# A change to a kernel

A Trainium2 kernel in raw Bass for eight cores. Each change is traced through the code before it is run; then its result is given, and at the end why.

## The inputs

From the reference program:

~~~python
D_MODEL = 1024
BATCH = 8
SEQ = 4096
DEPTH = 4
DEC_BATCH = 32
DEC_SEQ = 32
PAST_LEN = 4096
CHUNK = 64
N_MIXERS = 3
EXPAND = 2
D_INNER = EXPAND * D_MODEL
POOL_WINDOWS = (2, 4, 8, 16)
N_POOL_GROUPS = len(POOL_WINDOWS)
POOL_GROUP = D_INNER // N_POOL_GROUPS
POOL_HIST = max(POOL_WINDOWS) - 1
CONV_WIDTH = 31
CONV_HIST = CONV_WIDTH - 1
SGU_CHUNK = 128
SGU_HEADS = 4
SGU_HEAD_DIM = D_INNER // SGU_HEADS
RMS_EPS = 1e-6
LN_EPS = 1e-5
N_POOL = (DEPTH + 2) // 3
N_CONV = (DEPTH + 1) // 3
N_SGU = DEPTH // 3
kernel_name = 'hybrid_pool_conv_sgu_streaming_step'
def setup_inputs(seed: int = 0) -> dict:
    key = jax.random.key(seed)
    ks = jax.random.split(key, 24)
    nrm = jax.random.normal
    f32 = jnp.float32
    D, E = D_MODEL, D_INNER
    return {
        'x_prompt': nrm(ks[0], (BATCH, SEQ, D), f32),
        'x_sample': nrm(ks[1], (DEC_BATCH, DEC_SEQ, D), f32),
        'state_pool': nrm(ks[2], (N_POOL, DEC_BATCH, POOL_HIST, E), f32),
        'state_conv': 0.5 * nrm(ks[3], (N_CONV, DEC_BATCH, CONV_HIST, E), f32),
        'norm_g': 1.0 + 0.02 * nrm(ks[4], (DEPTH, D), f32),
        'pool_in_w': nrm(ks[5], (N_POOL, D, 2 * E), f32) * D ** -0.5,
        'pool_w': nrm(ks[6], (N_POOL, N_POOL_GROUPS, POOL_GROUP, POOL_GROUP), f32) * POOL_GROUP ** -0.5,
        'pool_scale': 1.0 + 0.02 * nrm(ks[7], (N_POOL, E), f32),
        'pool_out_w': nrm(ks[8], (N_POOL, E, D), f32) * E ** -0.5,
        'conv_in_w': nrm(ks[9], (N_CONV, D, 3 * E), f32) * D ** -0.5,
        'conv_w': nrm(ks[10], (N_CONV, CONV_WIDTH, E), f32) * CONV_WIDTH ** -0.5,
        'conv_b': 0.02 * nrm(ks[11], (N_CONV, E), f32),
        'conv_norm_g': 1.0 + 0.02 * nrm(ks[12], (N_CONV, E), f32),
        'conv_norm_b': 0.02 * nrm(ks[13], (N_CONV, E), f32),
        'conv_out_w': nrm(ks[14], (N_CONV, E, D), f32) * E ** -0.5,
        'sgu_in_w': nrm(ks[15], (N_SGU, D, 3 * E), f32) * D ** -0.5,
        'sgu_norm_g': 1.0 + 0.02 * nrm(ks[16], (N_SGU, E), f32),
        'sgu_norm_b': 0.02 * nrm(ks[17], (N_SGU, E), f32),
        'sgu_w': nrm(ks[18], (N_SGU, SGU_HEADS, SGU_CHUNK, SGU_CHUNK), f32) * SGU_CHUNK ** -0.5,
        'sgu_b': 1.0 + 0.02 * nrm(ks[19], (N_SGU, SGU_HEADS, SGU_CHUNK), f32),
        'sgu_out_w': nrm(ks[20], (N_SGU, E, D), f32) * E ** -0.5,
        'final_g': 1.0 + 0.02 * nrm(ks[21], (D,), f32),
    }
~~~

## The kernel

This version passes the check below. Parts that the changes do not touch are left out, as marked.

~~~python
import numpy as np
from contextlib import ExitStack
import concourse.bass as bass
import concourse.mybir as mybir
from concourse.bass_utils import run_bass_kernel_spmd
F32 = mybir.dt.float32
BF16 = mybir.dt.bfloat16
ALU = mybir.AluOpType
AF = mybir.ActivationFunctionType
D = 1024
E = 2048
SEQ = 4096
NCORE = 8
NSAMP = 4
SLEN = 32
NTOK = SEQ + NSAMP * SLEN
T = 384
NG = NTOK // T
LASTG = NG - 1
NTOT = 4 * NG
PROMPT_LAST = 256
RMS_EPS = 1e-6
LN_EPS = 1e-5
POOL_WINDOWS = (2, 4, 8, 16)
CPAD = 31
AGW = PROMPT_LAST + NSAMP * (CPAD + SLEN)
ASCW = CPAD + SEQ + NSAMP * (CPAD + SLEN)
ASW = AGW + 7
SEQN = 31 + T
SEGS = 31 + SLEN
SEQS0 = 31 + PROMPT_LAST
SEQSW = SEQS0 + NSAMP * SEGS
NRES = 16
NRING = 5
NSEQ = 3
NAGB = 3
NASH = 3
NWD = 3
NYM = 18
NBIG = 22
NXR = 5
NZP = 5
NGL = 2
NCAST = 8
NSTAGE = 3
NSTC = 4
P_NORMG = 0
P_FINALG = P_NORMG + 32
P_PSCALE = P_FINALG + 8
P_CONVW = P_PSCALE + 32
P_CONVB = P_CONVW + 512
P_CONVNG = P_CONVB + 16
P_CONVNB = P_CONVNG + 16
P_SGG = P_CONVNB + 16
P_SGB = P_SGG + 16
NPAR = P_SGB + 16
B_RATIO = 0
B_IDENT = B_RATIO + 64
NBC = B_IDENT + 32
B_BSB = NBC
B_MASK = B_BSB + 512
B_SGG = B_MASK + 128
B_SGB = B_SGG + 2048
NBCD = B_SGB + 2048
PIECE = 256
FIRST_RING = ((1, 4), (1, 5), (1, 6), (1, 7))
def chunk_names():
    out = []
    def pool(j):
        for gq in range(4):
            out.extend([("wg", j, gq), ("wt", j, gq, 0), ("wt", j, gq, 1)])
        out.extend(("pz", j, c) for c in range(8))
        out.extend(("po", j, m) for m in range(8))
        out.extend(("pu", j, c) for c in range(8))
# ... lines 75 to 85 left out
CHUNKS = chunk_names()
CHUNK = {name: i for i, name in enumerate(CHUNKS)}
NCH = len(CHUNKS)
STAGED = [c for gq in range(4) for c in (("wg", 0, gq), ("wt", 0, gq, 0), ("wt", 0, gq, 1))]
STAGED += [("pz", 0, c) for c in range(8)]
CASTS = [("po", 0, m) for m in range(8)]
# ... lines 92 to 97 left out
CASTNO = {name: i for i, name in enumerate(CASTS)}
def layer(n):
    return n // NG
def group(n):
    return n % NG
# ... lines 103 to 119 left out
RESIDENT = [
# ... lines 121 to 125 left out
def resident_before(l, name):
    return next(c for c in RESIDENT[l - 1] if resident_slot(c) == resident_slot(name))
def stages():
# ... lines 129 to 141 left out
    def outs(n, ms):
        for m in ms:
            yield ("out", n, m)
            yield ("add", n, m)
            if m > 0:
                yield ("store", n, m - 1)
# ... lines 148 to 180 left out
    def cast(n, i):
        for k in casts.get((layer(n), group(n), i), []):
            yield ("cast", n, k)
    def pool(n):
        l, g = layer(n), group(n)
        for ct in range(16):
# ... lines 187 to 234 left out
    ZSTEP = {9: (0, 3), 10: (3, 6), 11: (6, 9), 12: (9, 12), 13: (12, 16)}
    CENTRE = {4: (0, 2), 5: (2, 7), 6: (7, 12), 7: (12, 16)}
    def behind(what, n, s, lag):
        m, ct = (n, s - lag) if s >= lag else (n - 1, s + 16 - lag)
        if layer(m) == 1:
            yield (what, m, ct)
    def normed(n, s):
        if layer(n) != 1:
            return
        if s == 4:
            yield ("mean_out", n, 0)
        if s in CENTRE:
            for j in range(*CENTRE[s]):
                yield ("centre", n, j)
        if s - 1 in CENTRE:
            for j in range(*CENTRE[s - 1]):
                yield ("var", n, j)
        if s == 8:
            yield ("rstd", n, 0)
        if s in ZSTEP:
            for ct in range(*ZSTEP[s]):
                yield ("z", n, ct)
                yield ("swish", n, ct)
    def conv(n):
        g = group(n)
        for s in range(16):
            yield from behind("c16", n, s, 5)
            yield ("gl", n, s)
            yield ("a", n, s)
            yield from behind("taps", n, s, 4)
            yield from behind("wd", n, s, 1)
            yield from behind("get", n, s, 1)
            yield from behind("mean", n, s, 5)
            yield from normed(n - 1, s)
            yield from cast(n, s)
            if g == LASTG and s % 2 == 1:
                yield ("swap", n, s // 2)
            if 8 <= s < 12:
                yield ("sqs", n + 1, s - 8)
            if 9 <= s < 13:
                yield ("mss", n + 1, s - 9)
            if s == 12:
                yield ("root", n + 1, 0)
            if s in (14, 15):
                yield from norm(n + 1, s - 14)
            if s == 1 and g > 0:
                yield ("xin", n + 1, 0)
            if g == 0:
                if s == 0:
                    yield ("res", n - 1, 0)
                if s in (1, 2):
                    yield from outs(n - 1, range(4 * s - 4, 4 * s))
                if s == 3:
                    yield ("store", n - 1, 7)
            else:
                if s == 13:
                    yield ("res", n - 1, 0)
                if s == 15:
                    yield from outs(n - 1, (0, 1))
                if s < 3 and g > 1:
                    yield from outs(n - 2, (2 * s + 2, 2 * s + 3))
                if s == 3 and g > 1:
                    yield ("store", n - 2, 7)
    def conv_drain(n):
        for s in range(5):
            yield from behind("c16", n + 1, s, 5)
            if s == 4:
                yield ("vs", n + 1, 0)
            if s < 4:
                yield ("taps", n, 12 + s)
            if s == 0:
                yield ("wd", n, 15)
                yield ("get", n, 15)
            yield from behind("mean", n + 1, s, 5)
            if s < 3:
                yield from outs(n - 1, (2 * s + 2, 2 * s + 3))
        yield ("store", n - 1, 7)
        yield ("mean_out", n, 0)
        yield ("vs", n + 1, 1)
        yield ("vn", n + 1, 0)
        for j in range(8):
            yield ("centre", n, j)
        for j in range(8):
            yield ("var", n, j)
        for j in range(8, 16):
            yield ("centre", n, j)
        yield ("vs", n + 1, 2)
        yield ("vn", n + 1, 1)
        for j in range(8, 16):
            yield ("var", n, j)
        yield ("rstd", n, 0)
        yield ("res", n, 0)
        for ct in range(16):
            yield ("z", n, ct)
            yield ("swish", n, ct)
        yield ("bias", n, 0)
    FOLDSTEP = {2: 0, 5: 1, 8: 2, 11: 3}
# ... lines 332 to 350 left out
        for ct in range(16):
# ... lines 352 to 392 left out
def ring_chunks(what, n, i):
    if what == "fold":
        return [("wg", n, i), ("wt", n, i, 0), ("wt", n, i, 1)]
    if what == "out":
        return [(("po", 0, i), ("co", i), ("so", i), ("po", 1, i))[layer(n)]]
    if what == "z" and layer(n) == 1 and i % 2 == 0:
        return [("cz", i // 2)]
    if what == "z" and layer(n) == 2 and i % 2 == 0:
        return [("sz", i // 2)]
    if what == "us":
        return [("pu", 0 if layer(n) == 0 else 1, i)]
    return []
def ring_plan():
    order, place = [], {}
    for what, n, i in stages():
        for r, name in enumerate(ring_chunks(what, n, i)):
            place[(what, n, i, r)] = len(order)
            order.append(name)
    return order, place
class Marks:
    def __init__(self, known):
        self.known = known
        self.count = {}
        self.table = {}
    def up(self, name, *key):
        self.count[name] = self.count.get(name, 0) + 1
        self.table[key] = self.count[name]
        return 1
    def dma(self, name, *key):
        self.count[name] = self.count.get(name, 0) + 16
        self.table[key] = self.count[name]
        return 16
    def at(self, *key):
        return self.known[key] if self.known else 1
    def note(self, key, value):
        self.table[key] = value
class Waiter:
    def __init__(self, engine):
        self.engine = engine
        self.seen = {}
    def wait_ge(self, sem, value):
        if self.seen.get(id(sem), 0) < value:
            self.seen[id(sem)] = value
            self.engine.wait_ge(sem, value)
class Banks:
    def __init__(self):
        self.turn = 0
        self.holder = {}
    def next(self):
        b = self.turn
        self.turn = (b + 1) % 6
        return b
    def take(self, key, bank):
        before = self.holder.get(bank)
        self.holder[bank] = key
        return before
def emptied_by_act(key):
    if key[0] in ("v", "z", "gl", "vq", "vhist", "us", "ms", "fin", "mean", "var"):
        return True
    return key[0] == "ss" and key[-1] == 3
def build_once(known):
    nc = bass.Bass("TRN2", target_bir_lowering=False)
    C = Marks(known)
    ring_order, ring_place = ring_plan()
    def dram(name, shape, dt, kind):
        return nc.dram_tensor(name, shape, dt, kind=kind).ap()
# ... lines 459 to 473 left out
    def sb(name, shape, dt):
        return es.enter_context(nc.sbuf_tensor(name, shape, dt))
    def semaphore(name):
        return es.enter_context(nc.semaphore(name))
    ps = es.enter_context(nc.psum_tensor("ps", [128, 4096], F32))
# ... lines 479 to 482 left out
    ym = sb("ym", [128, NYM, T], BF16)
    xr = sb("xr", [128, NXR, T], F32)
    rs = sb("rs", [128, T], F32)
    par = sb("par", [128, NPAR], F32)
# ... lines 487 to 489 left out
    ones_e = sb("ones_e", [128, 128], BF16)
    ones_1 = sb("ones_1", [128, 128], BF16)
    epsb = sb("epsb", [128, 2], F32)
    RW = (212863 - 12 - (NRES + NRING) * 4096 - 12288 - 12352 - NYM * 768 - NXR * 1536 - 1536 - 32
          - (NPAR + NBC) * 4 - 2048 - 768 - 8) // 128 * 32
    R = sb("scratch", [128, RW], F32)
    RB = R[:, :].bitcast(BF16)
    def rf(off, n):
        assert off % 4 == 0 and off // 4 + n <= RW, (off, n, RW)
        return R[:, off // 4:off // 4 + n]
    def rb(off, n):
        assert off % 2 == 0 and off // 2 + n <= 2 * RW, (off, n, RW)
        return RB[:, off // 2:off // 2 + n]
# ... lines 503 to 506 left out
    rsl = rf(o_free, T)
    meanb = rf(o_free + 1536, T)
    o_t16 = o_free + 3072
    t16 = [rb(o_t16 + i * 768, T) for i in range(2)]
    o_ash = o_t16 + 1536
    ash = [rb(o_ash + b * 8 * ASW, 4 * ASW).rearrange("p (g t) -> p g t", g=4) for b in range(NASH)]
    o_agb = o_ash + NASH * 8 * ASW
# ... lines 514 to 516 left out
    o_cso = o_wdt + NWD * 2048
    o_sqs = o_cso + 1200 + NSTC * 496
    sqs = [rb(o_sqs + i * 768, T) for i in range(2)]
    cso = [rf(o_cso + i * 600, 150) for i in range(2)]
    stc = [rf(o_cso + 1200 + i * 496, NSAMP * CPAD) for i in range(NSTC)]
    spat = rf(0, 16 * T).rearrange("p (c t) -> p c t", t=T)
    bt = rf(24576, 2048).rearrange("p (c t) -> p c t", t=128)
# ... lines 524 to 535 left out
    vhist = [rf(o, 960).rearrange("p (c s r) -> p c s r", c=16, s=NSAMP) for o in (16768, 28672)]
# ... lines 537 to 546 left out
    tile_full = semaphore("tile_full")
    act_done = semaphore("act_done")
    dve_done = semaphore("dve_done")
    pool_done = semaphore("pool_done")
    const_in = [semaphore("const_in%d" % i) for i in range(4)]
    stage_in = [semaphore("stage_in%d" % i) for i in range(NSTAGE)]
    ring_in = [semaphore("ring_in%d" % i) for i in range(NRING)]
    resident_in = [semaphore("resident_in%d" % i) for i in range(NRES)]
    x_in = [semaphore("x_in%d" % i) for i in range(2)]
    xr_in = [semaphore("xr_in%d" % i) for i in range(NXR)]
    x_out = [semaphore("x_out%d" % i) for i in range(NXR)]
    xr8_in = semaphore("xr8_in")
    y_out = semaphore("y_out")
    a_out = [semaphore("a_out%d" % i) for i in range(NAGB)]
    ash_in = [semaphore("ash_in%d" % i) for i in range(NASH)]
    pad_out = semaphore("pad_out")
    stconv_in = [semaphore("stconv_in%d" % i) for i in range(NSTC)]
    conv_state_out = [semaphore("conv_state_out%d" % i) for i in range(2)]
    pool_state_in = semaphore("pool_state_in")
    pool_state_out = semaphore("pool_state_out")
    bias_in = semaphore("bias_in")
    affine_in = semaphore("affine_in")
    vn_out = [semaphore("vn_out%d" % i) for i in range(2)]
    cast_done = [semaphore("cast_done%d" % i) for i in range(NCAST)]
    def hk(n, k, c0=0, w=T):
        o = ((n % 2) * 8 + k) * T + c0
        return hb[:, o:o + w]
    def ymt(n, ct):
        if layer(n) in (0, 3):
            return ym2[:, ct, :] if n % 2 else ym[:, ct, :]
        return ym[:, (NRES * n + ct) % NYM, :]
    def bigt(n, ct):
        return big[(16 * n + ct) % NBIG]
    def bank(b, n, c0=0, p0=0, p1=128):
        return ps[p0:p1, b * 512 + c0:b * 512 + c0 + n]
    def bank_of(*key):
        return C.known[("bank",) + key] if C.known else 0
    def ring_slot(i):
        return NRES + i % NRING
    def gate_factor(n, ct):
        return zs[ct % 3] if layer(n) == 1 else zs[(16 * n + ct) % NZP]
    def glu_factor(ct):
        return zs[3 + ct % NGL]
    def x_source(l):
        return xT if l == 0 else xs[l - 1]
    def xr_slot(n, m):
        return (8 * n + m) % NXR
    def gate_done(n, ct):
        return ("ym", n, ct)
    blk = es.enter_context(nc.Block())
    @blk.tensor
    def _(e):
        pe = Waiter(e)
        B = Banks()
        def claim(key, b=None):
            b = B.next() if b is None else b
            C.note(("bank",) + key, b)
            old = B.take(key, b)
            if old is not None:
                if emptied_by_act(old):
                    pe.wait_ge(act_done, C.at("free", *old))
                else:
                    pe.wait_ge(dve_done, C.at("free", *old))
            return b
        def full(inst, *key):
            inst.then_inc(tile_full, C.up("tile_full", "full", *key))
        def ring_ready(i):
            if i < 12:
                pe.wait_ge(act_done, C.at("converted", i))
            else:
                pe.wait_ge(ring_in[i % NRING], C.at("ring_in", i))
        def ring_used(i):
            C.note(("ring_used", i), C.count["tile_full"])
        def resident_ready(name):
            if name[0] == "pv":
                pe.wait_ge(dve_done, C.at("free", "fold", name[1], name[2] // 2, 7))
            elif name[0] == "pz" and name[1] == 0:
                pe.wait_ge(act_done, C.at("converted", 12 + name[2]))
            else:
                pe.wait_ge(resident_in[resident_slot(name)], C.at("resident_in", name))
        def project(n, key, slot, m2):
            b = claim(key)
            for k in range(8):
                pe.wait_ge(dve_done, C.at("h", n, k))
                inst = e.matmul(bank(b, T), lhsT=slots[:, slot, k * 256 + m2 * 128:k * 256 + m2 * 128 + 128],
                                rhs=hk(n, k), start=(k == 0), stop=(k == 7))
            full(inst, *key)
            C.note(("h_last", n), C.count["tile_full"])
        def by_resident(n, key, name, m2):
            resident_ready(name)
            project(n, key, resident_slot(name), m2)
            C.note(("used", name), C.count["tile_full"])
        pe.wait_ge(pool_done, C.at("consts"))
        for what, n, i in stages():
            if what == "fold":
# ... lines 642 to 681 left out
                C.note(("full", "ms", n), C.count["tile_full"])
# ... lines 683 to 711 left out
            elif what == "out":
# ... lines 713 to 716 left out
                for k in range(16):
                    if layer(n) in (0, 3):
                        pe.wait_ge(dve_done, C.at(*gate_done(n, k)))
                    else:
                        pe.wait_ge(pool_done, C.at(*gate_done(n, k)))
                    inst = e.matmul(bank(b, T), lhsT=slots[:, ring_slot(r), k * 128:(k + 1) * 128],
                                    rhs=ymt(n, k), start=(k == 0), stop=(k == 15))
                full(inst, *key)
                ring_used(r)
            elif what == "taps":
# ... lines 727 to 730 left out
                b = claim(key)
                pe.wait_ge(ash_in[b2], C.at("ash_in", n, i))
                pe.wait_ge(pool_done, C.at("wd", n, i))
                for k in range(8):
                    for gq in range(4):
                        inst = e.matmul(bank(b, w, 0, 32 * gq, 32 * gq + 32),
                                        lhsT=wdt[w2][:, (gq * 8 + k) * 32:(gq * 8 + k) * 32 + 32],
                                        rhs=ash[b2][:, gq, k:k + w], start=(k == 0), stop=(k == 7))
                full(inst, *key)
            elif what == "mean":
                if i == 0:
                    claim(("mean", n), 6)
                pe.wait_ge(act_done, C.at("c16", n, i))
                inst = e.matmul(bank(6, T), lhsT=ones_e[:, :], rhs=t16[i % 2], start=(i == 0), stop=(i == 15))
                full(inst, "mean_step", n, i)
            elif what == "var":
                if i == 0:
                    claim(("var", n), 7)
                pe.wait_ge(act_done, C.at("sq16", n, i))
                inst = e.matmul(bank(7, T), lhsT=ones_e[:, :], rhs=ymt(n, i), start=(i == 0), stop=(i == 15))
                full(inst, "var_step", n, i)
            elif what == "vs":
                for q in range(4):
                    key = ("vq", n, i, q)
                    b = claim(key)
                    for c2 in range(2):
                        name = ("sv", 2 * q + c2)
                        resident_ready(name)
                        for k in range(8):
                            pe.wait_ge(dve_done, C.at("h", n, k))
                            inst = e.matmul(bank(b, 256, 256 * c2), lhsT=hk(n, k, 128 * i, 128),
                                            rhs=slots[:, resident_slot(name), k * 256:(k + 1) * 256],
# ... lines 763 to 766 left out
            elif what == "bias":
                key = (what, n)
                b = claim(key)
                pe.wait_ge(dve_done, C.at("wm"))
                for hd in range(4):
                    inst = e.matmul(bank(b, 128, 128 * hd), lhsT=ones_1[:, :], rhs=wm[:, 0, hd, :], start=True, stop=True)
                full(inst, *key)
            elif what == "ss":
                v = 1 if (group(n) == LASTG and i == 2) else 0
                for hd in range(4):
                    key = (what, n, i, hd)
                    b = claim(key)
                    pe.wait_ge(act_done, C.at("vn", n, i))
                    for m in range(4):
                        inst = e.matmul(bank(b, 128, 128 * m),
# ... lines 782 to 784 left out
    def columns(n):
        return slice(group(n) * T, group(n) * T + T)
    def load_rows(eng, e, n):
        if n > 0:
            eng.wait_ge(dve_done, C.at("h", n - 1, 7))
        if layer(n) > 0:
            for m in range(8):
                eng.wait_ge(x_out[xr_slot(n - NG, m)], C.at("x_out", n - NG, m))
        for hf in range(2):
            e.dma_start(out=xin[:, 4 * hf:4 * hf + 4, :],
                        in_=x_source(layer(n))[4 * hf:4 * hf + 4, :, columns(n)].rearrange("k p t -> p k t")).then_inc(
                x_in[hf], 16)
    def by_sample(ap, off, width):
        return ap.rearrange("p (s f) -> p s f", f=SEGS)[:, :, off:off + width]
    def rows_written(eng, n, ct):
        if layer(n) in (0, 3):
            if n == 1:
                eng.wait_ge(act_done, C.at("converted", len(STAGED) - 1))
            elif n == 3 * NG:
                eng.wait_ge(vn_out[0], 16)
                eng.wait_ge(vn_out[1], 16)
            elif n > 1:
                eng.wait_ge(tile_full, C.at("full", "out", n - 2, 7))
        else:
            before = NRES * n + ct - NYM
            eng.wait_ge(tile_full, C.at("full", "out", max(before // 16, NG - 1), 7))
# ... lines 811 to 819 left out
        before = 16 * n + ct - NZP
# ... lines 821 to 829 left out
    def _(e):
        act = Waiter(e)
        def done(inst, *key):
            inst.then_inc(act_done, C.up("act_done", *key))
        fed = 12
        def load_ring(upto):
            nonlocal fed
            while fed < min(upto, len(ring_order)):
                name = ring_order[fed]
                k = CASTNO[name]
                act.wait_ge(cast_done[k % NCAST], C.at("cast", k))
                act.wait_ge(tile_full, C.at("ring_used", fed - NRING))
                s = fed % NRING
                e.dma_start(out=slots[:, ring_slot(fed), :], in_=wq[CHUNK[name]]).then_inc(
                    ring_in[s], C.dma(("ring_in", s), "ring_in", fed))
                fed += 1
        def load_resident(l, name):
            k = CASTNO[name]
            act.wait_ge(cast_done[k % NCAST], C.at("cast", k))
            act.wait_ge(tile_full, C.at("used", resident_before(l, name)))
            s = resident_slot(name)
            e.dma_start(out=slots[:, s, :], in_=wq[CHUNK[name]]).then_inc(
                resident_in[s], C.dma(("resident_in", s), "resident_in", name))
        act.wait_ge(pool_done, C.at("consts"))
        for what, n, i in stages():
# ... lines 855 to 863 left out
                act.wait_ge(tile_full, C.at("full", "vhist", n, i))
# ... lines 865 to 878 left out
                        act.wait_ge(tile_full, C.at("full", "fin", n - 2))
# ... lines 880 to 884 left out
                    act.wait_ge(tile_full, C.at("full", "ms_step", n, i - 1))
                elif n > NG + 1:
                    act.wait_ge(tile_full, C.at("full", "ms_step", n - 1, 3))
# ... lines 888 to 890 left out
                act.wait_ge(tile_full, C.at("full", "ms", n))
# ... lines 892 to 898 left out
                act.wait_ge(tile_full, C.at("full", *key))
# ... lines 900 to 929 left out
            elif what == "gl":
                act.wait_ge(tile_full, C.at("full", *key))
# ... lines 932 to 935 left out
                else:
                    act.wait_ge(dve_done, C.at("ym", NG - 1, 15))
                done(e.activation(out=glu_factor(i), in_=bank(bank_of(*key), T), func=AF.Tanh, scale=0.5), "free", *key)
            elif what == "z":
                act.wait_ge(tile_full, C.at("full", *key))
# ... lines 941 to 943 left out
                act.wait_ge(tile_full, C.at("full", *key))
# ... lines 945 to 953 left out
            elif what == "fin":
                act.wait_ge(tile_full, C.at("full", "fin", n))
                if g > 0:
                    act.wait_ge(dve_done, C.at("y", n - 1, 7))
                done(e.activation(out=rsf, in_=bank(6, T), func=AF.Ln, bias=epsb[:, 0:1], scale=1.0), "free", "fin", n)
                act.wait_ge(act_done, C.at("free", "fin", n))
                done(e.activation(out=rsf, in_=rsf, func=AF.Exp, scale=-0.5), "rsf", n)
            elif what == "c16":
                act.wait_ge(dve_done, C.at("free", "taps", n, i))
                if i >= 2:
                    act.wait_ge(tile_full, C.at("full", "mean_step", n, i - 2))
                elif n > NG:
                    act.wait_ge(tile_full, C.at("full", "mean_step", n - 1, 14 + i))
                done(e.activation(out=t16[i % 2], in_=bigt(n, i), func=AF.Copy), "c16", n, i)
            elif what == "mean_out":
                act.wait_ge(tile_full, C.at("full", "mean_step", n, 15))
                if n > NG:
                    act.wait_ge(dve_done, C.at("centred", n - 1, 15))
                done(e.activation(out=meanb, in_=bank(6, T), func=AF.Copy), "free", "mean", n)
            elif what == "centre":
                act.wait_ge(dve_done, C.at("centred", n, i))
                rows_written(act, n, i)
                done(e.activation(out=ymt(n, i), in_=bigt(n, i), func=AF.Square), "sq16", n, i)
            elif what == "rstd":
                act.wait_ge(tile_full, C.at("full", "var_step", n, 15))
                if n > NG:
                    act.wait_ge(dve_done, C.at("scaled", n - 1, 15))
                done(e.activation(out=rsl, in_=bank(7, T), func=AF.Ln, bias=epsb[:, 1:2], scale=1.0), "free", "var", n)
                act.wait_ge(act_done, C.at("free", "var", n))
                done(e.activation(out=rsl, in_=rsl, func=AF.Exp, scale=-0.5), "rsl", n)
            elif what == "swish":
                act.wait_ge(dve_done, C.at("scaled", n, i))
                done(e.activation(out=bigt(n, i), in_=bigt(n, i), func=AF.Silu, bias=par[:, P_CONVNB + i:P_CONVNB + i + 1],
                                  scale=par[:, P_CONVNG + i:P_CONVNG + i + 1]), "swish", n, i)
            elif what == "vs":
                t = (3 * n + i) % 2
                if n == 2 * NG and i < 2:
                    act.wait_ge(tile_full, C.at("full", "taps", n - 1, 15))
                    for q in range(2):
                        act.wait_ge(conv_state_out[q], C.at("conv_state_out", 14 + q))
                for q in range(4):
                    act.wait_ge(tile_full, C.at("full", "vq", n, i, q))
                    if i >= 2 or n > 2 * NG:
                        before = 3 * n + i - 2
# ... lines 998 to 1001 left out
            elif what == "vn":
# ... lines 1003 to 1008 left out
                act.wait_ge(dve_done, C.at("vnmr", n, i))
                act.wait_ge(act_done, C.at("free", "vq", n, i, 3))
                if i >= 2 or n > 2 * NG:
                    before = 3 * n + i - 2
                    act.wait_ge(tile_full, C.at("full", "ss", before // 3, before % 3, 3))
# ... lines 1014 to 1021 left out
                act.wait_ge(tile_full, C.at("full", *key))
# ... lines 1023 to 1050 left out
    def _(e):
        dve = Waiter(e)
        def done(inst, *key):
            inst.then_inc(dve_done, C.up("dve_done", *key))
        for what, n, i in stages():
# ... lines 1056 to 1076 left out
                    dve.wait_ge(tile_full, C.at("full", *key))
# ... lines 1078 to 1145 left out
                dve.wait_ge(tile_full, C.at("full", *key))
# ... lines 1147 to 1153 left out
                done(e.tensor_tensor(out=dst, in0=bank(bank_of(*key), T), in1=dst, op=ALU.add), "free", *key)
# ... lines 1155 to 1160 left out
            elif what == "a":
                dve.wait_ge(tile_full, C.at("full", *key))
                dve.wait_ge(act_done, C.at("free", "gl", n, i))
                q = (16 * n + i) % NAGB
                before = 16 * n + i - NAGB
# ... lines 1166 to 1191 left out
                    dve.wait_ge(dve_done, C.at("cso2", i))
                    done(e.tensor_scalar(out=cso[i % 2], in0=cso[i % 2], scalar1=0.5, scalar2=None, op0=ALU.mult),
                         "free", *key)
            elif what == "taps":
                dve.wait_ge(tile_full, C.at("full", *key))
                before = 16 * n + i - NBIG
                if before >= 16 * NG:
                    dve.wait_ge(pool_done, C.at("ym", before // 16, before % 16))
                else:
                    dve.wait_ge(pool_state_out, C.at("pool_state_out", 0))
                b, pc = bank_of(*key), P_CONVB + i
                np_ = T if g != LASTG else PROMPT_LAST
                inst = e.tensor_scalar(out=bigt(n, i)[:, 0:np_], in0=bank(b, np_), scalar1=par[:, pc:pc + 1], scalar2=None,
                                       op0=ALU.add)
                if g == LASTG:
                    inst = e.tensor_scalar(out=bigt(n, i)[:, PROMPT_LAST:T].rearrange("p (s f) -> p s f", f=SLEN),
                                           in0=by_sample(bank(b, NSAMP * SEGS, PROMPT_LAST), CPAD, SLEN),
                                           scalar1=par[:, pc:pc + 1], scalar2=None, op0=ALU.add)
                done(inst, "free", *key)
            elif what == "centre":
                dve.wait_ge(act_done, C.at("free", "mean", n))
                done(e.tensor_tensor(out=bigt(n, i), in0=bigt(n, i), in1=meanb, op=ALU.subtract), "centred", n, i)
            elif what == "swish":
                dve.wait_ge(act_done, C.at("rsl", n))
                dve.wait_ge(act_done, C.at("sq16", n, i))
                done(e.tensor_tensor(out=bigt(n, i), in0=bigt(n, i), in1=rsl, op=ALU.mult), "scaled", n, i)
            elif what == "vs":
                t = (3 * n + i) % 2
                before = 3 * n + i - 2
                for q in range(4):
                    dve.wait_ge(act_done, C.at("free", "vq", n, i, q))
                    done(e.bn_stats(out=bst[t][:, 6 * q:6 * q + 6], in_=vraw[t][:, 512 * q:512 * q + 512]), "bst", n, i, q)
                dve.wait_ge(dve_done, C.at("bst", n, i, 3))
# ... lines 1225 to 1232 left out
            elif what == "bias":
                dve.wait_ge(tile_full, C.at("full", "bias", n))
                dve.wait_ge(bias_in, 16)
                dve.wait_ge(pool_done, C.at("ym", 2 * NG - 1, 15))
                b = bank_of("bias", n)
                for c in range(16):
# ... lines 1239 to 1243 left out
            elif what == "ss":
                dve.wait_ge(dve_done, C.at("free", "bias", 2 * NG - 1))
                dve.wait_ge(pool_done, C.at("ym", n - 1, 15))
                for hd in range(3):
                    key = (what, n, i, hd)
                    dve.wait_ge(tile_full, C.at("full", *key))
# ... lines 1250 to 1265 left out
                dve.wait_ge(tile_full, C.at("full", *key))
                dve.wait_ge(act_done, C.at("free", "z", n, i))
                zf = gate_factor(n, i)
                done(e.tensor_tensor(out=zf, in0=bank(bank_of(*key), T), in1=zf, op=ALU.mult), "free", *key)
# ... lines 1270 to 1278 left out
    def _(e):
        pool = Waiter(e)
        def done(inst, *key):
            inst.then_inc(pool_done, C.up("pool_done", *key))
# ... lines 1283 to 1288 left out
        for what, n, i in stages():
# ... lines 1290 to 1292 left out
            elif what == "hist":
                if n == 1:
                    pool.wait_ge(pool_done, C.at("ym", 3 * NG - 1, 15))
                for q in range(NSEQ):
                    e.memset(seq[q][:, 0:31], 0.0)
# ... lines 1298 to 1301 left out
            elif what == "wd":
                w2 = (16 * n + i) % NWD
                before = 16 * n + i - NWD
                if before >= 16 * NG:
                    pool.wait_ge(tile_full, C.at("full", "taps", before // 16, before % 16))
                else:
                    pool.wait_ge(tile_full, C.at("full", "a", NG, 0))
                pool.wait_ge(const_in[0], 16)
                pool.wait_ge(const_in[1], 16)
                wc = par[:, P_CONVW + i * 32:P_CONVW + i * 32 + 32]
                done(e.tensor_tensor(out=wdt[w2].rearrange("p (a b) -> p a b", b=32),
                                     in0=wc.unsqueeze(2).broadcast_to([128, 32, 32]),
                                     in1=bc[:, B_IDENT:B_IDENT + 32].unsqueeze(1).broadcast_to([128, 32, 32]),
                                     op=ALU.mult), "wd", n, i)
            elif what == "swish":
                pool.wait_ge(act_done, C.at("swish", n, i))
                pool.wait_ge(tile_full, C.at("full", "var_step", n, 15))
                done(e.tensor_tensor(out=ymt(n, i), in0=bigt(n, i), in1=gate_factor(n, i), op=ALU.mult), "ym", n, i)
            elif what == "ss":
                pool.wait_ge(act_done, C.at("free", "ss", n, i, 3))
                pool.wait_ge(dve_done, C.at("free", "bias", 2 * NG - 1))
                part = spat[:, 12:16, 128 * i:128 * i + 128]
                if g == LASTG and i == 2:
# ... lines 1325 to 1332 left out
            elif what == "su":
                pool.wait_ge(dve_done, C.at("free", "su", n, i))
                pool.wait_ge(pool_done, C.at("sbias", n, 2))
                rows_written(pool, n, i)
                done(e.tensor_tensor(out=ymt(n, i), in0=spat[:, i, :], in1=gate_factor(n, i), op=ALU.mult), "ym", n, i)
            elif what == "cast":
                c = CHUNK[CASTS[i]]
                if l == 0 and g == 0:
                    pool.wait_ge(act_done, C.at("converted", len(STAGED) - 1))
                elif l == 0:
                    pool.wait_ge(dve_done, C.at("ym", n, (i - 8) % 5 * 3 + 2))
                if i >= NCAST:
                    pool.wait_ge(cast_done[i % NCAST], C.at("cast", i - NCAST))
                e.dma_start(out=wq[c], in_=wst[c]).then_inc(cast_done[i % NCAST],
                                                            C.dma(("cast_done", i % NCAST), "cast", i))
# ... lines 1348 to 1350 left out
        def load_residual(n, m):
            s = xr_slot(n, m)
            before = 8 * n + m - NXR
            if before >= 0:
                sp.wait_ge(x_out[s], C.at("x_out", before // 8, before % 8))
            else:
                sp.wait_ge(dve_done, C.at("wm"))
            e.dma_start(out=xr[:, s, :], in_=x_source(layer(n))[m, :, columns(n)]).then_inc(
                xr_in[s], C.dma(("xr_in", s), "xr_in", n, m))
        for what, n, i in stages():
# ... lines 1361 to 1430 left out
                    sp.wait_ge(tile_full, C.at("full", "taps", before // 16, before % 16))
# ... lines 1432 to 1458 left out
def build_program():
    nc, table = build_once(None)
    return build_once(table)[0]
def _in_chunk(Wm, col0):
    blk = Wm[:, col0:col0 + 256].reshape(8, 128, 256).transpose(1, 0, 2)
    return np.ascontiguousarray(blk).reshape(128, 2048)
def _out_chunk(Wm, m):
    blk = Wm[:, m * 128:(m + 1) * 128].reshape(16, 128, 128).transpose(1, 0, 2)
    return np.ascontiguousarray(blk).reshape(128, 2048)
def _grp_chunk(Wg):
    blk = Wg.reshape(4, 128, 512).transpose(1, 0, 2)
    return np.ascontiguousarray(blk).reshape(128, 2048)
def _turned_chunk(Wm, gq, half):
    blk = Wm[512 * half:512 * half + 512, 512 * gq:512 * gq + 512].T.reshape(4, 128, 512).transpose(1, 0, 2)
    return np.ascontiguousarray(blk).reshape(128, 2048)
# ... lines 1474 to 1476 left out
        kind, at = name[0], name[1:]
# ... lines 1478 to 1487 left out
        elif kind in ("ca", "cg", "cz"):
# ... lines 1489 to 1491 left out
        elif kind in ("su", "sv", "sz"):
# ... lines 1493 to 1497 left out
def _colvec(v, nt):
    return np.asarray(v, np.float32).reshape(nt, 128).T
_PROG = {}
def kernel(x_prompt, x_sample, state_pool, state_conv, norm_g, pool_in_w, pool_w, pool_scale, pool_out_w,
# ... lines 1502 to 1506 left out
    par = np.zeros((128, NPAR), np.float32)
# ... lines 1508 to 1529 left out
    bcin[:, B_IDENT:B_IDENT + 32] = np.tile(0.5 * np.eye(32, dtype=np.float32), (4, 1))
# ... lines 1531 to 1551 left out
    R = res.results
# ... lines 1553 to 1577 left out
~~~

## The check

Each version is built for the chip and then run in the instruction-level simulator with its race detector on. The run must end, and the outputs must be finite and agree with the reference within bounds. A version can fail by a data race, a semaphore race, a deadlock, NaN or inf, wrong values, a read of memory that it has not written, or a refusal by the build. The simulator fills memory that was never written with NaN and refuses most reads of bytes that still belong to an earlier tile.

## Change 1, to the kernel above

~~~diff
--- before.py
+++ after.py
@@ -242,14 +242,17 @@
         if layer(n) != 1:
             return
         if s == 4:
+            yield ("mean", n, 0)
             yield ("mean_out", n, 0)
         if s in CENTRE:
             for j in range(*CENTRE[s]):
                 yield ("centre", n, j)
-        if s - 1 in CENTRE:
-            for j in range(*CENTRE[s - 1]):
-                yield ("var", n, j)
+                if j > 1:
+                    yield ("sqsum", n, j - 1)
+        if s == 7:
+            yield ("sqsum", n, 15)
         if s == 8:
+            yield ("var", n, 0)
             yield ("rstd", n, 0)
         if s in ZSTEP:
             for ct in range(*ZSTEP[s]):
@@ -258,13 +261,11 @@
     def conv(n):
         g = group(n)
         for s in range(16):
-            yield from behind("c16", n, s, 5)
             yield ("gl", n, s)
             yield ("a", n, s)
             yield from behind("taps", n, s, 4)
             yield from behind("wd", n, s, 1)
             yield from behind("get", n, s, 1)
-            yield from behind("mean", n, s, 5)
             yield from normed(n - 1, s)
             yield from cast(n, s)
             if g == LASTG and s % 2 == 1:
@@ -297,7 +298,6 @@
                     yield ("store", n - 2, 7)
     def conv_drain(n):
         for s in range(5):
-            yield from behind("c16", n + 1, s, 5)
             if s == 4:
                 yield ("vs", n + 1, 0)
             if s < 4:
@@ -305,23 +305,23 @@
             if s == 0:
                 yield ("wd", n, 15)
                 yield ("get", n, 15)
-            yield from behind("mean", n + 1, s, 5)
             if s < 3:
                 yield from outs(n - 1, (2 * s + 2, 2 * s + 3))
         yield ("store", n - 1, 7)
+        yield ("mean", n, 0)
         yield ("mean_out", n, 0)
         yield ("vs", n + 1, 1)
         yield ("vn", n + 1, 0)
         for j in range(8):
             yield ("centre", n, j)
         for j in range(8):
-            yield ("var", n, j)
+            yield ("var16", n, j)
         for j in range(8, 16):
             yield ("centre", n, j)
         yield ("vs", n + 1, 2)
         yield ("vn", n + 1, 1)
         for j in range(8, 16):
-            yield ("var", n, j)
+            yield ("var16", n, j)
         yield ("rstd", n, 0)
         yield ("res", n, 0)
         for ct in range(16):
@@ -507,7 +507,7 @@
     rsl = rf(o_free, T)
     meanb = rf(o_free + 1536, T)
     o_t16 = o_free + 3072
-    t16 = [rb(o_t16 + i * 768, T) for i in range(2)]
+    csum = rf(o_t16, T)
     o_ash = o_t16 + 1536
     ash = [rb(o_ash + b * 8 * ASW, 4 * ASW).rearrange("p (g t) -> p g t", g=4) for b in range(NASH)]
     o_agb = o_ash + NASH * 8 * ASW
@@ -517,6 +517,7 @@
     o_cso = o_wdt + NWD * 2048
     o_sqs = o_cso + 1200 + NSTC * 496
     sqs = [rb(o_sqs + i * 768, T) for i in range(2)]
+    sum16 = rb(o_sqs + 1536, T)
     cso = [rf(o_cso + i * 600, 150) for i in range(2)]
     stc = [rf(o_cso + 1200 + i * 496, NSAMP * CPAD) for i in range(NSTC)]
     spat = rf(0, 16 * T).rearrange("p (c t) -> p c t", t=T)
@@ -577,6 +578,9 @@
         return ym[:, (NRES * n + ct) % NYM, :]
     def bigt(n, ct):
         return big[(16 * n + ct) % NBIG]
+    def square32(n, ct):
+        first = (NRES * n + 2 * (ct % 8)) % NYM
+        return ym[:, first:first + 2, :].rearrange("p a t -> p (a t)").bitcast(F32)
     def bank(b, n, c0=0, p0=0, p1=128):
         return ps[p0:p1, b * 512 + c0:b * 512 + c0 + n]
     def bank_of(*key):
@@ -603,7 +607,10 @@
             C.note(("bank",) + key, b)
             old = B.take(key, b)
             if old is not None:
-                if emptied_by_act(old):
+                if old[0] == "taps":
+                    pe.wait_ge(act_done, C.at("free", *old))
+                    pe.wait_ge(dve_done, C.at("summed", *old[1:]))
+                elif emptied_by_act(old):
                     pe.wait_ge(act_done, C.at("free", *old))
                 else:
                     pe.wait_ge(dve_done, C.at("free", *old))
@@ -738,17 +745,19 @@
                                         rhs=ash[b2][:, gq, k:k + w], start=(k == 0), stop=(k == 7))
                 full(inst, *key)
             elif what == "mean":
-                if i == 0:
-                    claim(("mean", n), 6)
-                pe.wait_ge(act_done, C.at("c16", n, i))
-                inst = e.matmul(bank(6, T), lhsT=ones_e[:, :], rhs=t16[i % 2], start=(i == 0), stop=(i == 15))
-                full(inst, "mean_step", n, i)
+                claim(("mean", n), 6)
+                pe.wait_ge(dve_done, C.at("summed", n, 15))
+                full(e.matmul(bank(6, T), lhsT=ones_e[:, :], rhs=sum16, start=True, stop=True), "mean", n)
             elif what == "var":
+                claim(("var", n), 7)
+                pe.wait_ge(dve_done, C.at("sqsum", n, 15))
+                full(e.matmul(bank(7, T), lhsT=ones_e[:, :], rhs=sum16, start=True, stop=True), "var", n)
+            elif what == "var16":
                 if i == 0:
                     claim(("var", n), 7)
-                pe.wait_ge(act_done, C.at("sq16", n, i))
-                inst = e.matmul(bank(7, T), lhsT=ones_e[:, :], rhs=ymt(n, i), start=(i == 0), stop=(i == 15))
-                full(inst, "var_step", n, i)
+                pe.wait_ge(act_done, C.at("square", n, i))
+                full(e.matmul(bank(7, T), lhsT=ones_e[:, :], rhs=ymt(n, i), start=(i == 0), stop=(i == 15)), "var16", n, i)
+                C.note(("full", "var", n), C.count["tile_full"])
             elif what == "vs":
                 for q in range(4):
                     key = ("vq", n, i, q)
@@ -958,24 +967,45 @@
                 done(e.activation(out=rsf, in_=bank(6, T), func=AF.Ln, bias=epsb[:, 0:1], scale=1.0), "free", "fin", n)
                 act.wait_ge(act_done, C.at("free", "fin", n))
                 done(e.activation(out=rsf, in_=rsf, func=AF.Exp, scale=-0.5), "rsf", n)
-            elif what == "c16":
-                act.wait_ge(dve_done, C.at("free", "taps", n, i))
-                if i >= 2:
-                    act.wait_ge(tile_full, C.at("full", "mean_step", n, i - 2))
-                elif n > NG:
-                    act.wait_ge(tile_full, C.at("full", "mean_step", n - 1, 14 + i))
-                done(e.activation(out=t16[i % 2], in_=bigt(n, i), func=AF.Copy), "c16", n, i)
+            elif what == "taps":
+                act.wait_ge(tile_full, C.at("full", *key))
+                before = 16 * n + i - NBIG
+                if before >= 16 * NG:
+                    act.wait_ge(pool_done, C.at("ym", before // 16, before % 16))
+                else:
+                    act.wait_ge(pool_state_out, C.at("pool_state_out", 0))
+                    act.wait_ge(dve_done, C.at("ym", NG - 1, 15))
+                b, pc = bank_of(*key), P_CONVB + i
+                np_ = T if g != LASTG else PROMPT_LAST
+                inst = e.activation(out=bigt(n, i)[:, 0:np_], in_=bank(b, np_), func=AF.Identity,
+                                    bias=par[:, pc:pc + 1], scale=1.0)
+                if g == LASTG:
+                    inst = e.activation(out=bigt(n, i)[:, PROMPT_LAST:T].rearrange("p (s f) -> p s f", f=SLEN),
+                                        in_=by_sample(bank(b, NSAMP * SEGS, PROMPT_LAST), CPAD, SLEN), func=AF.Identity,
+                                        bias=par[:, pc:pc + 1], scale=1.0)
+                done(inst, "free", *key)
             elif what == "mean_out":
-                act.wait_ge(tile_full, C.at("full", "mean_step", n, 15))
+                act.wait_ge(tile_full, C.at("full", "mean", n))
                 if n > NG:
                     act.wait_ge(dve_done, C.at("centred", n - 1, 15))
                 done(e.activation(out=meanb, in_=bank(6, T), func=AF.Copy), "free", "mean", n)
             elif what == "centre":
                 act.wait_ge(dve_done, C.at("centred", n, i))
-                rows_written(act, n, i)
-                done(e.activation(out=ymt(n, i), in_=bigt(n, i), func=AF.Square), "sq16", n, i)
+                if g == LASTG:
+                    rows_written(act, n, i)
+                    dst = ymt(n, i)
+                elif i == 0:
+                    if n > NG:
+                        act.wait_ge(dve_done, C.at("scaled", n - 1, 15))
+                    dst = rsl
+                else:
+                    rows_written(act, n, 2 * (i % 8) + 1)
+                    if i > 8:
+                        act.wait_ge(dve_done, C.at("sqsum", n, i - 8))
+                    dst = square32(n, i)
+                done(e.activation(out=dst, in_=bigt(n, i), func=AF.Square), "square", n, i)
             elif what == "rstd":
-                act.wait_ge(tile_full, C.at("full", "var_step", n, 15))
+                act.wait_ge(tile_full, C.at("full", "var", n))
                 if n > NG:
                     act.wait_ge(dve_done, C.at("scaled", n - 1, 15))
                 done(e.activation(out=rsl, in_=bank(7, T), func=AF.Ln, bias=epsb[:, 1:2], scale=1.0), "free", "var", n)
@@ -1194,26 +1224,41 @@
                          "free", *key)
             elif what == "taps":
                 dve.wait_ge(tile_full, C.at("full", *key))
-                before = 16 * n + i - NBIG
-                if before >= 16 * NG:
-                    dve.wait_ge(pool_done, C.at("ym", before // 16, before % 16))
-                else:
-                    dve.wait_ge(pool_state_out, C.at("pool_state_out", 0))
+                if i > 0:
+                    dve.wait_ge(dve_done, C.at("summed", n, i - 1))
+                elif n > NG:
+                    dve.wait_ge(dve_done, C.at("summed", n - 1, 15))
+                if i == 15 and n > NG:
+                    dve.wait_ge(tile_full, C.at("full", "var", n - 1))
                 b, pc = bank_of(*key), P_CONVB + i
-                np_ = T if g != LASTG else PROMPT_LAST
-                inst = e.tensor_scalar(out=bigt(n, i)[:, 0:np_], in0=bank(b, np_), scalar1=par[:, pc:pc + 1], scalar2=None,
-                                       op0=ALU.add)
+                dst = sum16 if i == 15 else csum
+                parts = [(dst, bank(b, T), csum)]
                 if g == LASTG:
-                    inst = e.tensor_scalar(out=bigt(n, i)[:, PROMPT_LAST:T].rearrange("p (s f) -> p s f", f=SLEN),
-                                           in0=by_sample(bank(b, NSAMP * SEGS, PROMPT_LAST), CPAD, SLEN),
-                                           scalar1=par[:, pc:pc + 1], scalar2=None, op0=ALU.add)
-                done(inst, "free", *key)
+                    parts = [(dst[:, 0:PROMPT_LAST], bank(b, PROMPT_LAST), csum[:, 0:PROMPT_LAST]),
+                             (dst[:, PROMPT_LAST:T].rearrange("p (s f) -> p s f", f=SLEN),
+                              by_sample(bank(b, NSAMP * SEGS, PROMPT_LAST), CPAD, SLEN),
+                              csum[:, PROMPT_LAST:T].rearrange("p (s f) -> p s f", f=SLEN))]
+                for out, tile, before in parts:
+                    if i == 0:
+                        inst = e.tensor_scalar(out=out, in0=tile, scalar1=par[:, pc:pc + 1], scalar2=None, op0=ALU.add)
+                    else:
+                        inst = e.scalar_tensor_tensor(out=out, in0=tile, scalar=par[:, pc:pc + 1], in1=before,
+                                                      op0=ALU.add, op1=ALU.add)
+                done(inst, "summed", n, i)
             elif what == "centre":
                 dve.wait_ge(act_done, C.at("free", "mean", n))
+                dve.wait_ge(act_done, C.at("free", "taps", n, i))
                 done(e.tensor_tensor(out=bigt(n, i), in0=bigt(n, i), in1=meanb, op=ALU.subtract), "centred", n, i)
+            elif what == "sqsum":
+                dve.wait_ge(act_done, C.at("square", n, i))
+                if i > 1:
+                    dve.wait_ge(dve_done, C.at("sqsum", n, i - 1))
+                if i == 15:
+                    dve.wait_ge(tile_full, C.at("full", "mean", n))
+                done(e.tensor_tensor(out=sum16 if i == 15 else rsl, in0=rsl, in1=square32(n, i), op=ALU.add),
+                     "sqsum", n, i)
             elif what == "swish":
                 dve.wait_ge(act_done, C.at("rsl", n))
-                dve.wait_ge(act_done, C.at("sq16", n, i))
                 done(e.tensor_tensor(out=bigt(n, i), in0=bigt(n, i), in1=rsl, op=ALU.mult), "scaled", n, i)
             elif what == "vs":
                 t = (3 * n + i) % 2
@@ -1315,7 +1360,7 @@
                                      op=ALU.mult), "wd", n, i)
             elif what == "swish":
                 pool.wait_ge(act_done, C.at("swish", n, i))
-                pool.wait_ge(tile_full, C.at("full", "var_step", n, 15))
+                pool.wait_ge(tile_full, C.at("full", "var", n))
                 done(e.tensor_tensor(out=ymt(n, i), in0=bigt(n, i), in1=gate_factor(n, i), op=ALU.mult), "ym", n, i)
             elif what == "ss":
                 pool.wait_ge(act_done, C.at("free", "ss", n, i, 3))
~~~

### Trace

1. Hunks in order.
 - `normed`: adds `("mean", n, 0)`, `sqsum` stages and one `var`. `conv`, `conv_drain`: drop `c16` and the stepwise `mean`; the drain uses `var16`.
 - Buffers: `t16` becomes fp32 `csum` over the same 1536 bytes; new `sum16` (768 bytes) at `o_sqs + 1536`; `square32` views two `ym` rows as fp32.
 - PE: `claim` waits on two consumers of a taps bank; `mean` and `var` are single matmuls into banks 6 and 7.
 - ACT: takes the taps evacuation from `bank(b)` into `bigt`; squares go to `rsl`, `square32` or `ymt`.
 - DVE: taps accumulates into `csum`/`sum16`; `centre` and `sqsum` get new waits. Pool: waits on `("full","var",n)`.

2. Space. The scratch holds 212863-12-86016-12288-12352-13824-7680-1536-32-3040-2048-768-8 = 73259 bytes, rounded to 73216. `sum16` adds 768. Offsets `o_free` and `o_agb` to `o_wdt` come from left-out lines, so the total cannot be formed; `rb` asserts the bound at build. Whether a hidden small buffer shares that tail is likewise unseen. Nothing printed shows an overflow or an alias.

3. Sizes. NTOK is 4096+128 = 4224, NG = 11, LASTG = 10; conv covers n = 11 to 21. `square32(11,1)`: first = (176+2)%18 = 16, rows 16 and 17. `first` is always even, so the pair never passes row 17; two 768-byte rows make 384 fp32 values, equal to T. The view is legal.

4. Do the square rows still hold gated data being read? `rows_written(act, n, 2*(i%8)+1)`: for i = 1, ct = 3, before = 16n-15, which gives `out` of n-1, tile 7; row 2 gives 16n-16, the same group. For i = 8, ct = 1 gives group n-2, for rows 0 and 1. In `conv(n+1)`, `outs(n-1, ...)` runs at s = 0 to 2 and the squares of n begin at s = 4, so that wait is met without a cycle. For n = 11 the max clause gives out(10,7), issued at s = 2 of `conv(11)`. Rows are safe.

5. Is a square overwritten before it is summed? i = 9 shares its pair with i = 1 and waits `sqsum` 1; i = 15 shares with 7 and waits `sqsum` 7. i = 8 uses pair 0, which i = 0 never used because its dst is `rsl`. Steps: s = 5 yields centre 2..6 with sqsum 1..5, s = 6 sqsum 6..10, s = 7 sqsum 11..14 and then 15. DVE `sqsum` i waits `square` i, whose ACT instruction waits `centred` i, issued earlier on DVE. No cycle; every square has its sum. Square 0 in `rsl` precedes square 1 on `act_done`, so sqsum 1 reads written bytes.

6. `rsl` reuse. Square 0 waits `scaled(n-1,15)`; `rstd` waits full `var`, which waits `sqsum(n,15)`. The removed `sq16` wait in DVE `swish` is covered: `rsl` done follows that var, which follows all squares. In the last group, `var16` 15 waits `square` 15. Closed.

7. `sum16` reuse. DVE taps i = 15 writes it; `mean` waits `summed(n,15)`; `sqsum` 15 waits full `mean`; the next taps 15 waits full `var` of n-1. That var is at s = 8 of `conv(n)` and taps(n,15) at s = 3 of `conv(n+1)`. For LASTG, sum16 is only used by `mean`, issued after the drain loop. `csum` is chained by `summed(n,i-1)` and, at i = 0, by `summed(n-1,15)`. `csum` is first written whole at i = 0 by `tensor_scalar`; in the last group the two parts cover 0..255 and 256..383.

8. Banks 6 and 7. `mean` claims 6 and `var` 7, with start and stop both true, so nothing stale accumulates. `var` at s = 8 precedes `mss` at s = 9. `mean_out` frees 6 and `rstd` frees 7. Both keys are in `emptied_by_act`.

9. ACT writing `bigt`: taps(n,6) at s = 10 waits Pool `ym(n-1,0)`, produced from s = 9, and taps(n,15) waits `ym(n-1,9)` (s = 12 of the same conv). For the first 22 tiles the waits are `pool_state_out` and `("ym", NG-1, 15)`. DVE `centre` gained `("free","taps",n,i)`. Covered.

10. Operand rules. DVE `scalar_tensor_tensor` has one PSUM tensor input, `csum` in SBUF and a [128,1] scalar from `par`, all starting at partition 0. The bf16 output lies in SBUF. ACT Identity with a pointer bias is an ordinary form. Rounding a sum of 16 tiles to bf16 before the ones matmul costs about what per-tile rounding did; no clear value fault.

11. The taps bank itself. Before, one DVE instruction emptied it. Now ACT does `act.wait_ge(tile_full, C.at("full", *key))` and reads `bank(b, np_)`; DVE does `dve.wait_ge(tile_full, C.at("full", *key))` and reads `bank(b, T)`. Question: does anything hold one read until the other is over?
 - DVE's other waits are `summed(n,i-1)` or, at i = 0 for n > NG, `summed(n-1,15)`, and, for i = 15 and n > NG, full `var` of n-1. None names `("free","taps",n,i)`.
 - ACT's other waits are Pool `ym` or `pool_state_out` and the old DVE `ym`. None names `summed(n,i)`.
 - First trip, n = 11, i = 0, s = 4: both engines are released by the same matmul's increment. Middle trip, n = 15, i = 7: ACT waits `ym(14,1)`, DVE waits `summed(15,6)`; neither orders the pair. Last trip, n = 21, i = 15: the same, in two slices each.
 - `claim` waits on both engines, which protects the next PE write only.

12. Do two reads matter? The Trainium skill's PSUM page states that ScalarE read with VectorE read on one bank and 32-partition quadrant raises `PSUM_COLLISION` when they overlap, and that colliding readers mostly get wrong data. Both reads cover partitions 0 to 127 of the same bank, so all four quadrants collide. Sharing of a bank is avoided in the printed neighbours: in `ss`, hd 3 goes to ACT and hd 0..2 to DVE, each with its own claimed bank; in `vs`, DVE waits for ACT and reads `vraw`. This finding holds for each of the 176 conv tiles.

13. Cycle check after that. PE's claim over an old taps bank needs ACT and DVE taps at an earlier stage; ACT needs Pool stages already yielded. No semaphore gains a new producer engine: `summed`, `sqsum` stay on `dve_done`, `square` on `act_done`. No deadlock or semaphore race appears.

14. Weighing. Memory reuse, order and values close in the printed lines; the hidden offsets leave a small doubt over space and aliasing. The unordered ACT and DVE reads of each taps bank remain, first met at n = 11, i = 0. A detector that counts only conflicts with a write would let them pass, which is the main uncertainty. The forecast is a PSUM bank conflict.

Verdict before the run: it fails with a data race (chance of passing: 42 in 100).

### Result

The version failed with a data race.

~~~text
PsumBankConflict: PSUM bank conflict (core 0): Activation READ(ps) and the earlier DVE READ(ps) both use PSUM bank 2, partitions 0-31, and nothing orders them: the earlier instruction is DVE instruction #748 and engine Activation is only synchronized with DVE instructions through #744.
Prior Instruction I-41536 : DVE TensorScalarPtr out=[dt.float32@scratch_set+11136:[[18304, 128], [1, 384]]] in=[dt.float32@ps_set+1024:[[4096, 128], [1, 384]], dt.float32@par_set+584:[[664, 128], [1, 1]]] op0=AluOpType.add reverse0=False op1=AluOpType.bypass reverse1=False apply_transpose=False is_tensor_scalar_addr=False is_scalar_tensor_tensor=False is_tensor_tensor_scan=False negate_second_output=False  update:S[dve_done]++1
Current Instruction I-34044 : ACT Activation out=[dt.float32@scratch_set:[[18304, 128], [1, 384]]] in=[dt.float32@ps_set+1024:[[4096, 128], [1, 384]], dt.float32@par_set+584:[[664, 128], [1, 1]], 1, 0] func=ActivationFunctionType.Identity  update:S[act_done]++1
~~~

## Trying a fix

Steps 11 and 12 found it. Column 584 is P_CONVB, so i is 0; output offset 0 in scratch gives n = 11; PSUM offset 1024 is bank 2. ACT knows DVE only through #744, while csum's read is #748. One read must wait.

~~~diff
--- before.py
+++ after.py
@@ -1225,4 +1225,5 @@
             elif what == "taps":
                 dve.wait_ge(tile_full, C.at("full", *key))
+                dve.wait_ge(act_done, C.at("free", "taps", n, i))
                 if i > 0:
                     dve.wait_ge(dve_done, C.at("summed", n, i - 1))
~~~

DVE now reads each taps bank after ACT's last slice of it, and the new matmul still waits for both. ACT's taps waits name only earlier stages, so no cycle forms. No count or space changes. The risk is a fault hidden behind the first: sum16 ends the scratch, where left-out layer 0 or vs buffers may overlap it, and vs starts before the last mean reads it. That leaves moderate confidence. Chance of passing: 77 in 100.

The patched version passed the check.

The run confirms that ordering the two reads removes the conflict, and that nothing hidden behind it fails the check; the patched version was not run on a chip. The patch cures the fault. It gives up the overlap of the two reads, and DVE's sum now also waits for whatever holds ACT's read. "ACT's taps waits name only earlier stages" is false: `C.at("full", *key)` names the same stage's matmul, which still closes no cycle. That `sum16` ends the scratch was a guess at left-out offsets.

## Why change 1 failed

Two engines' accesses to one PSUM bank and quadrant must be ordered, even when both are reads. The rule comes from the message; the Trainium skill's PSUM page agrees, so overlapping reads would harm a chip (not run). Before the change DVE alone read the taps tile, and ACT's `c16` read `bigt` in SBUF after `("free", "taps", n, i)`.

The trace in hindsight. The forecast was right, and steps 11 and 12 decided it. One false detail, in step 11: "Before, one DVE instruction emptied it" fails in the last group, where the old code issued two `tensor_scalar` instructions, one for columns 0..255 and one for the sample columns; both were on DVE, so the conclusion stands. The recount confirms 73216 scratch bytes (18304 words in the message) and 176 conv tiles. Step 14's doubt, "counts only conflicts with a write", is settled: the message pairs two reads. Step 2's doubt about space is settled too, since the assert in `rb` held for `sum16`. Whether `sum16` aliases a hidden buffer rests on left-out lines, but the patched version passed, so the check found no harm from it.

To carry over. When a change makes a second engine read a PSUM tile, look for a wait, or a chain of waits, that orders the two readers: on trn2 ScalarE and VectorE reads of one bank and quadrant collide when they overlap in time, and a later matmul's waits on both do not order them.
